# A change to a kernel

A Trainium2 kernel in raw Bass. Each change is traced through the code before it is run; then its result is given, and at the end why.

## The inputs

From the reference program:

~~~python
D_MODEL = 1024
BATCH = 1
SEQ = 512
DEPTH = 1
D_RNN = D_MODEL
RNN_HEADS = 8
RNN_BLOCK = D_RNN // RNN_HEADS
RNN_CONV = 4
RG_C = 8.0
ATT_HEADS = 8
HEAD_DIM = 128
ATT_WIDTH = ATT_HEADS * HEAD_DIM
Q_BLOCK = 128
D_FF = 3 * D_MODEL
FFN_CONV = 3
EPS = 1e-6
IN_SPLITS = (D_RNN, D_RNN, ATT_WIDTH, ATT_WIDTH, ATT_WIDTH, D_MODEL, D_MODEL)
D_IN = sum(IN_SPLITS)
CHUNK = 64
LEFT_CHUNKS = 8
BAND = LEFT_CHUNKS + 1
EPS_2 = 1e-5
D_FF_2 = 2816
SSD_HEADS = 16
SSD_HEAD_DIM = 64
SSD_INNER = SSD_HEADS * SSD_HEAD_DIM
SSD_GROUPS = 2
SSD_STATE = 128
CONV_WIDTH = 4
CONV_DIM = SSD_INNER + 2 * SSD_GROUPS * SSD_STATE
ATT_HEAD_DIM = 64
ATT_INNER = ATT_HEADS * ATT_HEAD_DIM
MAX_REL = 256
MIX_WIDTH = SSD_INNER + ATT_INNER
PROJ_DIM = SSD_INNER + CONV_DIM + SSD_HEADS + 3 * ATT_INNER
_drawn_inputs = setup_inputs
def setup_inputs(seed=0):
    out = dict(first_inputs(seed))
    for name, value in second_inputs(seed + 1).items():
        if name != "x":
            out[name + "_2"] = value
    return out
def setup_inputs(seed=0):
    import zlib
    import numpy as np
    out = dict(_drawn_inputs(seed))
    spreads = {}
    factors = {'conv_b': 4.909,
     'rg_ba': 37.598,
     'rg_bx': 8.0,
     'q_norm_g': 8.0,
     'k_norm_g': 8.0,
     'ffn_conv_b': 8.0,
     'ffn1_norm_2': 7.065,
     'mix_norm_2': 11.895,
     'conv_b_2': 29.282,
     'ssd_norm_2': 121.722,
     'rel_bias_2': 36.23,
     'ffn2_norm_2': 30.112,
     'final_norm_2': 22.394,
     'd_skip_2': 64.0}
    for name, (base, spread) in spreads.items():
        noise = np.random.default_rng([zlib.crc32(name.encode()), seed]).standard_normal(out[name].shape)
        drawn = base * np.exp(spread * noise) if base else spread * noise
        out[name] = __import__('jax').numpy.asarray(drawn.astype(out[name].dtype))
    for name, factor in factors.items():
        out[name] = (out[name] * factor).astype(out[name].dtype)
    return out
~~~

## The kernel

This version passes the check below. Parts that the changes do not touch are left out, as marked.

~~~python
import numpy as np
import concourse.bass as bass
from concourse import mybir
from contextlib import ExitStack
F32 = mybir.dt.float32
F32R = mybir.dt.float32r
BF16 = mybir.dt.bfloat16
ACT = mybir.ActivationFunctionType
ALU = mybir.AluOpType
AX = mybir.AxisListType
P = 128
S = 512
D = 1024
KD = D // P
HEADS = 8
NJ1 = 3 * D // P
NJ2 = 2816 // P
NT = S // P
RING = 4
BLOCKS = 8
UNIT = BLOCKS * P
ARENA_COLS = 26 * S + 264
EPS1 = 1e-6
EPS2 = 1e-5
NEG = -1e30
SEG_OFF = [0, 512, 1024, 896]
SEG_BANK = [(0, 0), (1, 0), (2, 0), (1, 384)]
SEG_W = [S - P * i for i in range(NT)]
BANK_PART = [(0, 512, 0), (1, 512, 512), (2, 256, 1024)]
TRI = 1280
U_ADA = 0
U_HEAD = U_ADA + RING
HEAD_UNITS = 12
U_OUT1 = U_HEAD + HEADS * HEAD_UNITS
U_UP1 = U_OUT1 + 8
U_DN1 = U_UP1 + 2 * NJ1
U_UPA = U_DN1 + 24
U_DNA = U_UPA + 2 * NJ2
U_BC = U_DNA + 24
U_PAIR = U_BC + 5
PAIR_UNITS = 8
U_OUT2 = U_PAIR + 4 * PAIR_UNITS
U_UPB = U_OUT2 + 12
U_DNB = U_UPB + 2 * NJ2
N_UNITS = U_DNB + 24
ADA_FIRST = 16
ADA_BY_PE = (1, 4, 6, 9, 12, 14)
ADA_BY_DVE = tuple(_c for _c in range(ADA_FIRST) if _c not in ADA_BY_PE)
N_FIRST = len(ADA_BY_DVE)
SPLIT_BEFORE = {U_HEAD: 0}
for _from, _to, _n in ((U_HEAD, U_OUT1, 7 * HEADS), (U_OUT1, U_UP1, 8), (U_UP1, U_DN1, 2 * NJ1),
                       (U_DN1, U_UPA, 24), (U_UPA, U_DNA, 2 * NJ2), (U_DNA, U_BC, 24), (U_BC, U_PAIR, 5),
                       (U_PAIR, U_OUT2, 28), (U_OUT2, U_UPB, 12), (U_UPB, U_DNB, 2 * NJ2)):
    SPLIT_BEFORE[_to] = SPLIT_BEFORE[_from] + _n
Q, K, ADA0, V, ADA1, XR, ADA2, YR, ADA3, GA, GATES, GB = range(HEAD_UNITS)
HEAD_SPLIT = {Q: (0, 0), K: (1, 1), V: (2, 0), XR: (3, 1), YR: (4, 0), GA: (5, 1), GB: (6, 0),
              HEAD_UNITS + Q: (7, 0), HEAD_UNITS + K: (8, 1)}
HEAD_ADA = (ADA0, ADA1, ADA2, ADA3)
BIAS = 7
def split_at(base, loc):
    if base == U_HEAD:
        n, slot = HEAD_SPLIT[loc]
        return SPLIT_BEFORE[base] + n, slot
    if base == U_PAIR and loc > BIAS:
        return SPLIT_BEFORE[base] + loc - 1, (base + loc) % 2
    return SPLIT_BEFORE[base] + loc, (base + loc) % 2
def per_iteration(base, stride):
    return 7 if base in (U_HEAD, U_PAIR) else stride
POOL_TILES = 3
POOL_LOW = {8: 0, 24: 3, 32: 6, 40: 9, 48: 12}
LOW = {0: 0, 8: 8, 16: 13, 24: 21, 32: 26, 40: 31, 48: 36}
VEC_SIZES = [("c", 8), ("ada_b", 48), ("norm1_g", 8), ("conv_w", 32), ("conv_b", 8), ("rg_ba", 8),
# ... lines 73 to 76 left out
VEC = {}
# ... lines 78 to 81 left out
N_VEC = _at
def program(nc, xt_in, vec_in, ada_in, stream, out):
    ctx = ExitStack()
    with ctx:
        def sb(name, shape, dt=F32):
            return ctx.enter_context(nc.sbuf_tensor(name, shape, dt))
        def sem(name):
            return ctx.enter_context(nc.semaphore(name))
        XT = sb("XT", [P, KD * S])
        HH = sb("HH", [P, KD * S], F32R)
        HL = sb("HL", [P, KD * S], F32R)
        with ExitStack() as hidden:
            FH = hidden.enter_context(nc.sbuf_tensor("FH", [P, NJ1 * S], F32R))
            FL = hidden.enter_context(nc.sbuf_tensor("FL", [P, NJ1 * S], F32R))
        with ExitStack() as mixers:
            ARENA = mixers.enter_context(nc.sbuf_tensor("ARENA", [P, ARENA_COLS], F32))
            MIX = mixers.enter_context(nc.sbuf_tensor("MIX", [P, KD * S], F32))
            MH = mixers.enter_context(nc.sbuf_tensor("MH", [P, 4 * S], F32R))
            ML = mixers.enter_context(nc.sbuf_tensor("ML", [P, 4 * S], F32R))
            PARTS = mixers.enter_context(nc.sbuf_tensor("PARTS", [P, 2 * TRI], F32R))
        region = ctx.enter_context(nc.sbuf_tensor("region", [P, 2 * NJ1 * S], F32))
        ring = sb("ring", [P, RING, UNIT])
        WH = sb("WH", [P, 2, UNIT], F32R)
        WL = sb("WL", [P, 2, UNIT], F32R)
        vec = sb("vec", [P, N_VEC])
        MOD = sb("MOD", [P, 48])
# ... lines 108 to 115 left out
        ADA = sb("ADA", [P, 4 * P])
# ... lines 117 to 120 left out
        ones = sb("ones", [P, P])
# ... lines 122 to 129 left out
        SS = sb("SS", [P, S])
        SQ = sb("SQ", [P, S])
        RT = sb("RT", [P, S])
        RS = sb("RS", [P, S])
        TG = sb("TG", [P, 2, S])
        CG = sb("CG", [P, 2, S])
        CV = sb("CV", [P, 2, S])
        def arena():
            at = [0]
            def take(n):
                at[0] += n
                assert at[0] <= ARENA_COLS, at[0]
                return ARENA[:, at[0] - n:at[0]]
            return take
        def mixer1_tiles():
            t = arena()
            d = {n: t(S) for n in "QR QSQ KR KSQ RQ RK VT GY SGA SGB XC RG IG AD TH M2 IX HS YA YB".split()}
            d.update(QN=d["QR"], KN=d["KR"], RSQ=d["RQ"], RSK=d["RK"], A2=d["M2"], ML=d["M2"], U=d["IX"])
            d["XR"] = t(S + 4)[:, 0:S + 3]
            d["PH"], d["PL"] = PARTS[:, 0:TRI], PARTS[:, TRI:2 * TRI]
            for n in ("AZ", "AT"):
                d[n] = t(TRI)
            d["EZ"] = d["LP"] = d["PP"] = d["AZ"]
            d["VF"] = d["AZ"][:, 0:S]
            return d
# ... lines 155 to 187 left out
        bank = [ctx.enter_context(nc.psum_tensor(f"bank{b}", [P, S], F32)) for b in range(8)]
        def v(name, k=0, n=1):
            return vec[:, VEC[name] + k:VEC[name] + k + n]
        def vd(name, k):
            return vec[:, bass.ds(k + VEC[name], 1)]
        def tile_of(T, m):
            return T[:, m * S:(m + 1) * S] if isinstance(m, int) else T[:, bass.ds(m * S, S)]
        def first_unit(col):
            return ring[:, col, :] if col < RING else ARENA[:, (col - RING) * UNIT:(col - RING + 1) * UNIT]
        def seg_bank(first, i, lo=0):
            b, c = SEG_BANK[i]
            return bank[first[b]][:, c + lo:c + SEG_W[i]]
# ... lines 200 to 223 left out
        res_done = sem("res_done")
        sq_done = sem("sq_done")
        ss_done = sem("ss_done")
        ss_clear = sem("ss_clear")
        ms_done = sem("ms_done")
        rt_done = sem("rt_done")
        rc_done = sem("rc_done")
        dg_done = sem("dg_done")
        rs_done = sem("rs_done")
        h_mul = sem("h_mul")
        h_add = sem("h_add")
        up_act = sem("up_act")
        ff_done = sem("ff_done")
        N_RES = 6
        names = ("q_evac k_evac v_evac v_tr xr_evac q_ms k_ms rq_done rk_done rsq rsk qn_done kn_done "
                 "gy_done conv_done z_done absz_done ez_done lnp_done p_done ph_done pl_done s_done att_done pv_done "
                 "sga_done sgb_done r_mm i_mm rg_sig ig_sig a_dec th_dec a2_done m2_done mult_done "
                 "ix_done u_done scan_done ya_done yb_done mix_done").split()
        q = {n: sem("m1_" + n) for n in names}
        cgv_act = sem("cgv_act")
        cg_dve = sem("cg_dve")
        cv_dve = sem("cv_dve")
        names = ("bc_conv bc_tap bc_silu dt_z dt_abs dt_exp dt_ln dt_sp dt_la cs_done tr_dt tr_evac "
                 "g_mm g_evac g_mask xs_conv xs_tap xs_silu xs_tr xd_done sel_done csb_done "
                 "dd_done ed_done mm_done y_mm y_skip z_silu yz_done yss_done qk_evac v_evac v_tr pv_mm "
                 "s_mm s_add s_max s_neg s_exp s_rec s_nrm t_mm t_evac o_high o_low "
                 "yms yrt yrc ydg yrs ynorm").split()
        r = {n: sem("m2_" + n) for n in names}
        block = ctx.enter_context(nc.Block())
        @block.sync
        def _(sp):
            sp.dma_start(vec[:, :], vec_in).then_inc(vec_in_s, 16)
            for u in range(RING):
                sp.dma_start(ring[:, u, :], stream[u]).then_inc(arrived[u], 16)
            for i in range((ADA_FIRST - RING) // 2):
                if i == 1:
                    sp.dma_start(XT[:, :], xt_in).then_inc(x_in_s, 16)
                two = slice(2 * i * UNIT, 2 * (i + 1) * UNIT)
                sp.dma_start(ARENA[:, two], ada_in[:, two]).then_inc(ada_arrived[i], 16)
            def next_unit(base, loc, i, stride):
                u = base + loc + RING
                src = stream[u] if isinstance(i, int) else stream[bass.ds(i * stride + u, 1)].rearrange("a p n -> (a p) n")
                sp.dma_start(ring[:, u % RING, :], src).then_inc(arrived[u % RING], 16)
            def after_split(base, loc, i=0, stride=0):
                sp.wait_ge(w_low, i * per_iteration(base, stride) + (split_at(base, loc)[0] + 1))
                next_unit(base, loc, i, stride)
            def all_split(base, units, body=4):
                with sp.Fori(0, units // body) as i:
                    for j in range(body):
                        after_split(base, j, i, body)
            for col in range(RING):
                if col in ADA_BY_DVE:
                    sp.wait_ge(ada_mul, ADA_BY_DVE.index(col) + 1)
                else:
                    sp.wait_ge(unit_done, col + 1)
                next_unit(U_ADA, col, 0, 0)
            with sp.Fori(0, HEADS) as h:
# ... lines 281 to 300 left out
            for k in range(0, KD, 2):
                sp.wait_ge(h_mul, 8 * (N_RES - 1) + k + 2)
                sp.dma_start(out[:, k * S:(k + 2) * S], XT[:, k * S:(k + 2) * S]).then_inc(out_s, 16)
            sp.wait_ge(out_s, 16 * KD // 2)
        @block.gpsimd
        def _(pool):
            n = [0]
            def step(ins):
                n[0] += 1
                ins.then_inc(pool_step, 1)
                pool.wait_ge(pool_step, n[0])
            def keep(t, cmp, fill, pattern, mult, base=0):
                step(nc.gpsimd.affine_select(out=t, in_=t, compare_op=cmp, fill=fill, base=base,
                                             pattern=pattern, channel_multiplier=mult))
# ... lines 315 to 330 left out
            def split(base, loc, n, i=0, stride=0, per=0):
                u = base + loc
                slot = split_at(base, loc)[1]
                pool.wait_ge(w_high, i * per + (n + 1))
                nc.gpsimd.tensor_tensor(WL[:, slot, :], ring[:, u % RING, :], WH[:, slot, :].bitcast(F32),
                                        ALU.subtract).then_inc(w_low, 1)
            def split_units(first, end):
                start = U_OUT1 if first < U_PAIR else U_OUT2
                loops = (end - first) // 4
                if loops > 1:
                    with pool.Fori(0, loops) as i:
                        for j in range(4):
                            split(start, first - start + j, SPLIT_BEFORE[start] + first - start + j, i, 4, 4)
                else:
                    loops = 0
                for u in range(first + 4 * loops, end):
                    split(start, u - start, SPLIT_BEFORE[start] + u - start)
            def lows(before):
                for k in range(POOL_TILES):
                    pool.wait_ge(h_high, before + k + 1)
                    nc.gpsimd.tensor_tensor(tile_of(HL, k), tile_of(MIX, k), tile_of(HH, k).bitcast(F32),
                                            ALU.subtract).then_inc(pool_low, 1)
# ... lines 353 to 365 left out
            GS = mixer2_tiles()["GS"]
# ... lines 367 to 388 left out
        def _(pe):
            mm = nc.tensor.matmul
            def unit_wait(base, loc, i=0, stride=0):
                u = base + loc
                pe.wait_ge(arrived[u % RING], 16 * (u // RING + 1) + i * (16 * (stride // RING)))
            def blk(base, loc, b, n=1):
                return ring[:, (base + loc) % RING, b * P:(b + n) * P]
            def part(W, base, loc, b):
                return W[:, split_at(base, loc)[1], b * P:(b + 1) * P]
            def split_wait(base, loc, i=0, per=0):
                pe.wait_ge(w_low, i * per + (split_at(base, loc)[0] + 1))
            def low_wait(before, k):
                if before in POOL_LOW and k < POOL_TILES:
                    pe.wait_ge(pool_low, POOL_LOW[before] + k + 1)
                else:
                    pe.wait_ge(h_low, LOW[before] + k + 1 - (POOL_TILES if before in POOL_LOW else 0))
            def product(out_ap, base, loc, xh, xl, n, start=True, stop=True, ready=None):
                for k in range(n):
                    if ready is not None:
                        pe.wait_ge(h_high, ready + k + 1)
                    mm(out_ap, part(WL, base, loc, k), xh(k), start=(start and k == 0), stop=False)
                    mm(out_ap, part(WH, base, loc, k), xh(k), start=False, stop=False)
                for k in range(n):
                    if ready is not None:
                        low_wait(ready, k)
                    last = mm(out_ap, part(WH, base, loc, k), xl(k), start=False, stop=(stop and k == n - 1))
                return last
            def project(out_ap, base, loc, i=0, stride=0, ready=None):
                split_wait(base, loc, i, per_iteration(base, stride))
                product(out_ap, base, loc, lambda k: tile_of(HH, k), lambda k: tile_of(HL, k), KD,
                        ready=ready).then_inc(unit_done, 1)
            def token_sums(b):
                for t in range(NT):
                    last = mm(bank[b][:, t:t + 1], SS[:, t * P:(t + 1) * P], ones[:, 0:1], start=True, stop=True)
                return last
            def spread(b):
                return mm(bank[b][:, :], ones[:, :], RT[:, :], start=True, stop=True)
            def sum_squares(n):
                pe.wait_ge(ss_done, 8 * (n + 1))
                token_sums(7).then_inc(ms_done, 1)
                pe.wait_ge(dg_done, n + 1)
                spread(7).then_inc(rs_done, 1)
            def ada(col, n, i=0, per=0):
                pe.wait_ge(ada_sum, i * per + (n + 1))
                mm(bank[6][:, bass.ds(col, 1)], ADA[:, (n % 4) * P:(n % 4 + 1) * P], ones[:, 0:1],
                   start=True, stop=True).then_inc(unit_done, 1)
            pe.wait_ge(consts, 1)
            pe.wait_ge(vec_in_s, 16)
            for col in range(ADA_FIRST):
                if col in ADA_BY_DVE:
                    n = ADA_BY_DVE.index(col)
                    pe.wait_ge(ada_sum, n + 1)
                    last = mm(bank[6][:, col:col + 1], ADA[:, (n % 4) * P:(n % 4 + 1) * P], ones[:, 0:1], start=True, stop=True)
                else:
                    if col < RING:
                        unit_wait(U_ADA, col)
                    else:
                        pe.wait_ge(ada_arrived[(col - RING) // 2], 16)
                    for k in range(KD):
                        last = mm(bank[6][:, col:col + 1], first_unit(col)[:, k * P:(k + 1) * P], v("c", k),
                                  start=(k == 0), stop=(k == KD - 1))
                last.then_inc(unit_done if col < RING else ada_col, 1)
                if col == 10:
                    pe.wait_ge(sum0_done, KD - 1)
                    token_sums(7).then_inc(ms_done, 1)
            pe.wait_ge(dg_done, 1)
            spread(7).then_inc(rs_done, 1)
            M = mixer1_tiles()
            def head_q(h, ready):
                project(bank[0][:, :], U_HEAD, Q, h, HEAD_UNITS, ready=ready)
            def head_rest(h):
                def proj(b, loc):
                    project(bank[b][:, :], U_HEAD, loc, h, HEAD_UNITS)
                pe.wait_ge(q["rg_sig"], h + 1)
                proj(1, K)
# ... lines 464 to 467 left out
                pe.wait_ge(q["q_evac"], 2 * h + 2)
                mm(bank[0][:, :], ones[:, :], M["QSQ"], start=True, stop=True).then_inc(q["q_ms"], 1)
                pe.wait_ge(q["k_evac"], 2 * h + 2)
                mm(bank[1][:, :], ones[:, :], M["KSQ"], start=True, stop=True).then_inc(q["k_ms"], 1)
                pe.wait_ge(q["yb_done"], h + 1)
                proj(7, XR)
# ... lines 474 to 494 left out
                pe.wait_ge(q["rk_done"], h + 1)
                mm(bank[1][:, :], blk(U_HEAD, GATES, 0), M["XC"], start=True, stop=True).then_inc(q["r_mm"], 1)
                pe.wait_ge(q["gy_done"], h + 1)
                mm(bank[5][:, :], blk(U_HEAD, GATES, 1), M["XC"], start=True, stop=True).then_inc(unit_done, 1)
                pe.wait_ge(q["rq_done"], h + 1)
                proj(0, GB)
# ... lines 501 to 511 left out
            def head_out(h):
                pe.wait_ge(q["att_done"], 3 * h + 3)
                pe.wait_ge(q["sga_done"], h + 1)
                for i in range(NT):
                    last = mm(bank[7][:, i * P:S], M["VT"][:, i * P:(i + 1) * P],
                              M["AT"][:, SEG_OFF[i]:SEG_OFF[i] + SEG_W[i]], start=(i == 0), stop=(i == NT - 1))
                last.then_inc(q["pv_done"], 1)
# ... lines 519 to 530 left out
            def ffn(u_up, u_dn, nj, before, n_res, conv, ready):
                with pe.Fori(0, nj // 2) as i:
                    for jl in range(2):
                        if conv:
                            pe.wait_ge(cg_dve, i * 4 + (2 * jl + 2))
                        else:
                            pe.wait_ge(up_act, i * 2 + (before + jl + 1))
                        project(bank[2 * jl][:, :], u_up, 2 * jl, i, 4, ready=None if jl else ready)
                        if conv:
                            pe.wait_ge(cv_dve, i * 4 + (2 * jl + 2))
                        else:
                            pe.wait_ge(ff_done, i * 2 + (before + jl + 1))
                        project(bank[2 * jl + 1][:, :], u_up, 2 * jl + 1, i, 4)
                with pe.Fori(0, 2) as i:
                    for m in range(4):
                        pe.wait_ge(res_done, i * 4 + (8 * n_res + m - 3))
                        for n in range(3):
                            if m == 0:
                                pe.wait_ge(ff_done, 2 + before + min((n + 1) * BLOCKS, nj))
                            split_wait(u_dn, 3 * m + n, i, 12)
                            product(bank[4 + m][:, :], u_dn, 3 * m + n,
                                    lambda k: tile_of(FH, n * BLOCKS + k), lambda k: tile_of(FL, n * BLOCKS + k),
                                    min(BLOCKS, nj - n * BLOCKS), n == 0, n == 2).then_inc(unit_done, 1)
# ... lines 554 to 558 left out
            N = mixer2_tiles()
# ... lines 560 to 563 left out
            def g_product(g):
                for i in (0, 1, 3, 2):
                    last = mm(seg_bank((0, 1, 2), i), N["BT"][:, g * S + i * P:g * S + (i + 1) * P],
                              N["CT"][:, g * S + i * P:(g + 1) * S], start=(i != 3), stop=True, skip_group_check=True)
                last.then_inc(r["g_mm"], 1)
# ... lines 569 to 584 left out
            def pair(t, is_last):
                def proj(b, loc):
                    project(bank[b][:, :], U_PAIR, loc, t, PAIR_UNITS)
                def source_rows(a, b):
                    pe.wait_ge(r["xs_silu"], 2 * t + a + 1)
                    for i in range(NT):
                        last = nc.tensor.transpose(bank[b][:, i * P:(i + 1) * P], N["XS"][a][:, i * P:(i + 1) * P], ident[:, :])
                    last.then_inc(r["xs_tr"], 1)
                def spread_cs(a, hh, b):
                    pe.wait_ge(r["sel_done"], 4 * t + 2 * a + hh + 1)
                    pe.wait_ge(r["cs_done"], 3)
                    mm(bank[b][:, :], N["SELH"][:, hh * P:(hh + 1) * P], N["CSH"], start=True, stop=False)
                    mm(bank[b][:, :], N["SELH"][:, hh * P:(hh + 1) * P], N["CSL"], start=False, stop=True).then_inc(r["csb_done"], 1)
                def head_y(a, hh, b):
                    pe.wait_ge(r["mm_done"], 4 * t + 2 * a + hh + 1)
                    for i in range(NT):
                        last = mm(bank[b][hh * 64:(hh + 1) * 64, i * P:S], N["XD"][a][:, i * P + hh * 64:i * P + (hh + 1) * 64],
                                  N[f"ED{hh}"][:, SEG_OFF[i]:SEG_OFF[i] + SEG_W[i]], start=(i == 0), stop=(i == NT - 1))
                    last.then_inc(r["y_mm"], 1)
# ... lines 604 to 615 left out
                def turn(hh):
                    pe.wait_ge(r["s_nrm"], 8 * t + 4 * hh + 4)
                    for j in range(NT):
                        for i in range(j, NT):
                            b, c = SEG_BANK[j]
                            b = (5, 6, 0)[b]
                            at = SEG_OFF[3 - i] + j * P
                            last = nc.tensor.transpose(bank[b][:, c + (i - j) * P:c + (i - j + 1) * P],
                                                       N["SC"][:, at:at + P], ident[:, :])
                    last.then_inc(r["t_mm"], 1)
                def values(hh):
                    pe.wait_ge(r["t_evac"], 6 * t + 3 * hh + 6)
                    for j in range(NT):
                        last = mm(bank[7][hh * 64:(hh + 1) * 64, j * P:S], N["V2"][:, j * P + hh * 64:j * P + (hh + 1) * 64],
                                  N["PT"][:, SEG_OFF[j]:SEG_OFF[j] + SEG_W[j]], start=(j == 0), stop=(j == NT - 1))
                    last.then_inc(r["pv_mm"], 1)
# ... lines 632 to 663 left out
                if is_last:
                    pe.wait_ge(r["yss_done"], 8)
                    token_sums(4).then_inc(r["yms"], 1)
                    turn(1)
                    pe.wait_ge(r["ydg"], 1)
                    spread(4).then_inc(r["yrs"], 1)
                else:
                    proj(3, 8)
# ... lines 672 to 698 left out
                        last.then_inc(unit_done, 1)
                    elif k == 11:
                        last.then_inc(r["yms"], 1)
            sum_squares(4)
            ffn(U_UPB, U_DNB, NJ2, NJ1 + NJ2, 5, False, 48)
            sum_squares(5)
        @block.scalar
        def _(act):
            A = nc.scalar.activation
            def norm(n, eps):
                A(sqrt_scratch[:, :], one[:, :], ACT.Sqrt)
                act.wait_ge(ms_done, n + 1)
                A(RS[:, 0:NT], bank[7][:, 0:NT], ACT.Sqrt, bias=eps[:, :], scale=1.0 / D).then_inc(rt_done, 1)
            def weight_high(base, loc, i=0, stride=0):
                u = base + loc
                act.wait_ge(arrived[u % RING], i * (16 * (stride // RING)) + 16 * (u // RING + 1))
                A(WH[:, split_at(base, loc)[1], :], ring[:, u % RING, :], ACT.Copy).then_inc(w_high, 1)
            def weights_only(base, units, body=4):
                with act.Fori(0, units // body) as i:
                    for j in range(body):
                        act.wait_ge(unit_done, i * body + (base + j + 1))
                        weight_high(base, j + 2, i, body)
            def high(n, col=None):
                for k in range(KD):
                    act.wait_ge(h_mul, 8 * n + k + 1)
                    if col is None:
                        A(tile_of(HH, k), tile_of(MIX, k), ACT.Copy).then_inc(h_high, 1)
                    else:
                        A(tile_of(HH, k), tile_of(MIX, k), ACT.Identity, bias=MOD[:, col + k:col + k + 1]).then_inc(h_high, 1)
            def high_of_mix(done, before):
                for k in range(KD):
                    act.wait_ge(done, before + k + 1)
                    A(tile_of(HH, k), tile_of(MIX, k), ACT.Copy).then_inc(h_high, 1)
            for s_, by in ((up_act, 2), (q["rg_sig"], 1), (q["ig_sig"], 1), (r["t_evac"], 3)):
                act.sem_inc(s_, by)
# ... lines 734 to 737 left out
            act.wait_ge(prep_a, 1)
            A(lam_t[:, 8:16], lam_t[:, 0:8], ACT.Exp, scale=-1.0).then_inc(prep_a, 1)
            act.wait_ge(prep_a, 2)
            A(lam_t[:, 16:24], lam_t[:, 8:16], ACT.Ln, bias=one[:, :]).then_inc(prep_a, 1)
            A(aneg[:, :], v("a_log_2"), ACT.Exp).then_inc(prep_a, 1)
            act.wait_ge(consts, 1)
# ... lines 744 to 746 left out
            for k in range(KD):
                A(tile_of(MIX, k), tile_of(XT, k), ACT.Square).then_inc(sq0_done, 1)
            norm(0, eps1)
            weight_high(U_HEAD, 0)
# ... lines 751 to 753 left out
            M = mixer1_tiles()
            with act.Fori(0, HEADS) as h:
                def finished(loc):
                    act.wait_ge(unit_done, h * HEAD_UNITS + (U_HEAD + loc + 1))
# ... lines 758 to 768 left out
                act.wait_ge(q["q_ms"], h + 1)
                A(M["RQ"], bank[0][:, :], ACT.Sqrt, bias=eps1[:, :], scale=1.0 / P).then_inc(q["rq_done"], 1)
                act.wait_ge(q["k_ms"], h + 1)
                A(M["RK"], bank[1][:, :], ACT.Sqrt, bias=eps1[:, :], scale=1.0 / P).then_inc(q["rk_done"], 1)
                finished(XR)
                A(M["XR"][:, 3:3 + S], bank[7][:, :], ACT.Copy).then_inc(q["xr_evac"], 1)
# ... lines 775 to 783 left out
                act.wait_ge(q["absz_done"], 3 * h + 3)
                A(M["EZ"], M["AZ"], ACT.Exp, scale=-1.0).then_inc(q["ez_done"], 1)
                act.wait_ge(q["ez_done"], h + 1)
                A(M["LP"], M["EZ"], ACT.Ln, bias=one[:, :]).then_inc(q["lnp_done"], 1)
                finished(GA)
                A(M["SGA"], bank[7][:, :], ACT.Sigmoid).then_inc(q["sga_done"], 1)
                act.wait_ge(q["r_mm"], h + 1)
                A(M["RG"], bank[1][:, :], ACT.Sigmoid, bias=vd("rg_ba", h)).then_inc(q["rg_sig"], 1)
                finished(GATES)
                A(M["IG"], bank[5][:, :], ACT.Sigmoid, bias=vd("rg_bx", h)).then_inc(q["ig_sig"], 1)
                act.wait_ge(q["rg_sig"], h + 2)
                A(M["TH"], M["RG"], ACT.Tanh, scale=nc8[:, bass.ds(h, 1)]).then_inc(q["th_dec"], 1)
# ... lines 796 to 828 left out
            def ffn(u_up, before):
                with act.Fori(0, NJ2 // 2) as i:
                    for jl in range(2):
                        act.wait_ge(unit_done, i * 4 + (u_up + 2 * jl + 1))
                        weight_high(u_up, 2 * jl + 2, i, 4)
                        act.wait_ge(ff_done, i * 2 + (before + jl + 1))
                        A(TG[:, jl, :], bank[2 * jl][:, :], ACT.Silu).then_inc(up_act, 1)
                        act.wait_ge(unit_done, i * 4 + (u_up + 2 * jl + 2))
                        weight_high(u_up, 2 * jl + 3, i, 4)
                        act.wait_ge(f_tmp, i * 2 + (before + jl + 1))
                        A(tile_of(FH, i * 2 + jl), TG[:, jl, :], ACT.Copy).then_inc(f_high, 1)
# ... lines 840 to 843 left out
            N = mixer2_tiles()
            for n in range(4):
# ... lines 846 to 852 left out
                T = N["BT"] if n < 2 else N["CT"]
# ... lines 854 to 863 left out
            def conv(a, b, loc, t, it=0):
                act.wait_ge(unit_done, it * PAIR_UNITS + (U_PAIR + loc + 1))
                weight_high(U_PAIR, loc + 2, it, PAIR_UNITS)
                act.wait_ge(r["y_skip"], 2 * t + a + 1)
                A(N["XS"][a], bank[b][:, :], ACT.Identity, bias=vd("conv_b_2", t + 4 * a),
                  scale=vd("conv_w_2", t + (3 * 12 + 4 * a))).then_inc(r["xs_conv"], 1)
            def silu(a, t):
                act.wait_ge(r["xs_tap"], 6 * t + 3 * a + 3)
                A(N["XS"][a], N["XS"][a], ACT.Silu).then_inc(r["xs_silu"], 1)
            def silu_z(a, b, t):
                act.wait_ge(r["yz_done"], 2 * t + a + 1)
                A(N["ZS"][a], bank[b][:, :], ACT.Silu).then_inc(r["z_silu"], 1)
            def g_evac(g):
                act.wait_ge(r["g_mm"], g + 1)
                for b, w, at in BANK_PART:
                    A(N["GS"][:, g * TRI + at:g * TRI + at + w], bank[b][:, 0:w], ACT.Copy).then_inc(r["g_evac"], 1)
# ... lines 880 to 890 left out
            def next_q(loc, it=0):
                act.wait_ge(unit_done, it * PAIR_UNITS + (U_PAIR + loc + 1))
                weight_high(U_PAIR, loc + 2, it, PAIR_UNITS)
                A(N["Q2"], bank[4][:, :], ACT.Copy, scale=0.125).then_inc(r["qk_evac"], 1)
            next_q(2)
            def pair(t, is_last):
                def finished(loc):
                    act.wait_ge(unit_done, t * PAIR_UNITS + (U_PAIR + loc + 1))
                def decay(a, hh):
                    act.wait_ge(r["dd_done"], 16 * t + 8 * a + 4 * hh + 4)
                    A(N[f"ED{hh}"], N[f"ED{hh}"], ACT.Exp).then_inc(r["ed_done"], 1)
                def soften(hh):
                    act.wait_ge(r["s_neg"], 2 * t + hh + 1)
                    for i in range(NT):
                        at, w = SEG_OFF[3 - i], (i + 1) * P
                        A(N["SC"][:, at:at + w], N["SC"][:, at:at + w], ACT.Exp, bias=N["nmx"][:, i:i + 1],
                          accum_out=N["sm"][:, i:i + 1]).then_inc(r["s_exp"], 1)
                def turned(hh):
                    act.wait_ge(r["t_mm"], 2 * t + hh + 1)
                    for b, w, at in BANK_PART:
                        A(N["PT"][:, at:at + w], bank[(5, 6, 0)[b]][:, 0:w], ACT.Copy).then_inc(r["t_evac"], 1)
# ... lines 912 to 931 left out
                if is_last:
                    act.wait_ge(r["yms"], 1)
                    A(RS[:, 0:NT], bank[4][:, 0:NT], ACT.Sqrt, bias=eps2[:, :], scale=1.0 / D).then_inc(r["yrt"], 1)
                    turned(1)
                else:
# ... lines 937 to 943 left out
                act.wait_ge(r["pv_mm"], 2 * t + 2)
                A(tile_of(MH, t), bank[7][:, :], ACT.Copy).then_inc(r["o_high"], 1)
            with act.Fori(0, 3) as t:
                pair(t, False)
# ... lines 948 to 961 left out
        def _(dve):
            V = nc.vector
            TT = V.tensor_tensor
            def STT(out_ap, in0, scalar, in1, op0, op1):
                return V.scalar_tensor_tensor(out=out_ap, in0=in0, scalar=scalar, in1=in1, op0=op0, op1=op1)
            def clear_ss(n):
                V.memset(SS[:, :], 0.0).then_inc(ss_clear, 1)
                dve.wait_ge(ss_clear, n)
            def squares(x, at, sem_ss=ss_done):
                dve.wait_ge(sem_ss, at)
                TT(SQ[:, :], x, x, ALU.mult).then_inc(sq_done, 1)
            def low(k, before, x, shift=None):
                dve.wait_ge(h_high, before + k + 1)
                high = tile_of(HH, k).bitcast(F32)
                if shift is None:
                    TT(tile_of(HL, k), x, high, ALU.subtract).then_inc(h_low, 1)
                else:
                    STT(tile_of(HL, k), x, shift(k), high, ALU.add, ALU.subtract).then_inc(h_low, 1)
            def inverse_diagonal(recip_done, count, diag_done):
                V.reciprocal(RS[:, NT:2 * NT], RS[:, 0:NT]).then_inc(recip_done, 1)
                dve.wait_ge(recip_done, count)
                TT(RT[:, :].rearrange("p (i m) -> p i m", m=P), ident[:, :].unsqueeze(1).to_broadcast([P, NT, P]),
                   RS[:, NT:2 * NT].unsqueeze(2).to_broadcast([P, NT, P]), ALU.mult).then_inc(diag_done, 1)
            def inverse(n):
                dve.wait_ge(rt_done, n + 1)
                inverse_diagonal(rc_done, n + 1, dg_done)
            def norm(n, gain, before, shift=None):
                if n:
                    inverse(n)
                dve.wait_ge(rs_done, n + 1)
                for k in range(KD):
                    STT(tile_of(MIX, k), tile_of(XT, k), gain(k), bank[7][:, :], ALU.mult, ALU.mult).then_inc(h_mul, 1)
                for k in range(POOL_TILES if before in POOL_LOW else 0, KD):
                    low(k, before, tile_of(MIX, k), shift)
            def low_of_mix(before):
                for k in range(POOL_TILES, KD):
                    low(k, before, tile_of(MIX, k))
            def residual(n, first_unit, per, gate, banks, one_more=None):
                clear_ss(CLEAR[n])
                with dve.Fori(0, 2) as i:
                    for m in range(4):
                        dve.wait_ge(unit_done, i * (4 * per) + (first_unit + per * (m + 1)))
                        x = tile_of(XT, i * 4 + m)
                        g = gate(i * 4 + m)
                        STT(x, bank[banks + m][:, :], g, x, ALU.mult, ALU.add).then_inc(res_done, 1)
                        dve.wait_ge(res_done, i * 4 + (8 * n + m + 1))
                        TT(SQ[:, :], x, x, ALU.mult).then_inc(sq_done, 1)
                        dve.wait_ge(sq_done, i * 4 + (SQ_BEFORE[n] + m + 1))
                        TT(SS[:, :], SS[:, :], SQ[:, :], ALU.add).then_inc(ss_done, 1)
                        dve.wait_ge(ss_done, i * 4 + (8 * n + m + 1))
            CLEAR = [0, 1, 2, 3, 5, 6]
            SQ_BEFORE = [0, 8, 16, 24, 40, 48]
            for s_, by in ((ff_done, 2), (cg_dve, 4), (cv_dve, 4), (q["yb_done"], 1), (r["y_skip"], 2), (r["yz_done"], 2), (r["xd_done"], 1),
                          (r["o_low"], 1)):
                dve.sem_inc(s_, by)
            M = mixer1_tiles()
            V.memset(eps1[:, :], EPS1)
            V.memset(eps2[:, :], EPS2)
            V.memset(zero[:, :], 0.0)
            V.memset(one[:, :], 1.0).then_inc(prep_v, 1)
            for s_ in (res_done, sq_done, ss_done):
                dve.sem_inc(s_, 8)
            dve.wait_ge(vec_in_s, 16)
            def ada(unit, n, i=0, per=0):
                TT(TG[:, :, :].rearrange("p a n -> p (a n)").rearrange("p (k m) -> p k m", m=P),
                   unit.rearrange("p (k m) -> p k m", m=P),
                   v("c", 0, KD).unsqueeze(2).to_broadcast([P, KD, P]), ALU.mult).then_inc(ada_mul, 1)
                dve.wait_ge(ada_mul, i * per + (n + 1))
                V.tensor_reduce(ADA[:, (n % 4) * P:(n % 4 + 1) * P],
                                TG[:, :, :].rearrange("p a n -> p (a n)").rearrange("p (k m) -> p m k", m=P),
                                AX.X, ALU.add).then_inc(ada_sum, 1)
                dve.wait_ge(ada_sum, i * per + (n + 1))
            for n, col in enumerate(ADA_BY_DVE):
# ... lines 1035 to 1040 left out
                if col < RING:
                    dve.wait_ge(arrived[col], 16)
                else:
                    dve.wait_ge(ada_arrived[(col - RING) // 2], 16)
                ada(first_unit(col), n)
            dve.wait_ge(prep_a, 4)
# ... lines 1047 to 1059 left out
            dve.wait_ge(mod_done, 1)
            STT(G1[:, :], MOD[:, 8:16], one[:, :], v("norm1_g", 0, KD), ALU.add, ALU.mult).then_inc(prep_v, 1)
            dve.wait_ge(prep_v, 8)
            norm(0, lambda k: G1[:, k:k + 1], 0, lambda k: MOD[:, k:k + 1])
            with dve.Fori(0, HEADS) as h:
                def head_ada(j):
                    u = U_HEAD + HEAD_ADA[j]
                    dve.wait_ge(arrived[u % RING], h * (16 * (HEAD_UNITS // RING)) + 16 * (u // RING + 1))
                    ada(ring[:, u % RING, :], N_FIRST + j, h, 4)
# ... lines 1069 to 1072 left out
                dve.wait_ge(q["rsq"], h + 1)
                STT(M["QN"], M["QR"], qg[:, :], M["RSQ"], ALU.mult, ALU.mult).then_inc(q["qn_done"], 1)
                dve.wait_ge(q["rk_done"], h + 1)
                V.reciprocal(M["RSK"], M["RK"]).then_inc(q["rsk"], 1)
                dve.wait_ge(q["rsk"], h + 1)
                STT(M["KN"], M["KR"], v("k_norm_g"), M["RSK"], ALU.mult, ALU.mult).then_inc(q["kn_done"], 1)
                dve.wait_ge(q["xr_evac"], h + 1)
                V.tensor_scalar(M["XC"], M["XR"][:, 0:S], vd("conv_w", h), vd("conv_b", h), ALU.mult, ALU.add).then_inc(q["conv_done"], 1)
                for k in range(1, 4):
                    dve.wait_ge(q["conv_done"], 4 * h + k)
                    STT(M["XC"], M["XR"][:, k:k + S], vd("conv_w", h + 8 * k), M["XC"], ALU.mult, ALU.add).then_inc(q["conv_done"], 1)
                dve.wait_ge(q["lnp_done"], h + 1)
                for b, w, at in BANK_PART:
                    STT(M["PP"][:, at:at + w], bank[2 + b][:, 0:w], zero[:, :], M["LP"][:, at:at + w], ALU.max, ALU.add).then_inc(q["p_done"], 1)
                dve.wait_ge(q["ph_done"], h + 1)
                TT(M["PL"], M["PP"], M["PH"].bitcast(F32), ALU.subtract).then_inc(q["pl_done"], 1)
# ... lines 1089 to 1093 left out
                dve.wait_ge(q["a2_done"], h + 1)
                STT(M["M2"], M["A2"], one[:, :], M["TH"], ALU.add, ALU.mult).then_inc(q["m2_done"], 1)
                dve.wait_ge(q["conv_done"], 4 * h + 4)
                dve.wait_ge(q["ig_sig"], h + 2)
# ... lines 1098 to 1138 left out
            def ffn(u_up, before):
                with dve.Fori(0, NJ2 // 2) as i:
                    for jl in range(2):
                        dve.wait_ge(unit_done, i * 4 + (u_up + 2 * jl + 2))
                        dve.wait_ge(up_act, i * 2 + (2 + before + jl + 1))
                        TT(TG[:, jl, :], TG[:, jl, :], bank[2 * jl + 1][:, :], ALU.mult).then_inc(f_tmp, 1)
                        dve.wait_ge(f_high, i * 2 + (before + jl + 1))
                        TT(tile_of(FL, i * 2 + jl), TG[:, jl, :], tile_of(FH, i * 2 + jl).bitcast(F32), ALU.subtract).then_inc(ff_done, 1)
# ... lines 1147 to 1149 left out
            N = mixer2_tiles()
# ... lines 1151 to 1166 left out
            def taps(a, b, t):
                dve.wait_ge(r["xs_conv"], 2 * t + a + 1)
                for k in (1, 2, 3):
                    STT(N["XS"][a][:, k:S], bank[b][:, 0:S - k], vd("conv_w_2", t + ((3 - k) * 12 + 4 * a)),
                        N["XS"][a][:, k:S], ALU.mult, ALU.add).then_inc(r["xs_tap"], 1)
                    dve.wait_ge(r["xs_tap"], 6 * t + 3 * a + k)
            def select(a, hh, t, reused=True):
                if reused:
                    dve.wait_ge(r["csb_done"], 4 * t + 2 * a + hh - 1)
                V.tensor_copy(N["SELH"][:, hh * P:(hh + 1) * P],
                              ident[:, bass.ds(t * 2 + (8 * a + hh), 1)].to_broadcast([P, P])).then_inc(r["sel_done"], 1)
# ... lines 1178 to 1183 left out
            def pair(t, is_last):
                def with_dt(a, b):
                    dve.wait_ge(r["xs_tr"], 2 * t + a + 1)
                    dtt = N["DTT"].rearrange("p (i h) -> p i h", h=16)[:, :, bass.ds(t * 2 + 8 * a, 2)]
                    TT(N["XD"][a].rearrange("p (i h c) -> p i h c", i=NT, h=2),
                       bank[b][:, :].rearrange("p (i h c) -> p i h c", i=NT, h=2),
                       dtt.unsqueeze(3).to_broadcast([P, NT, 2, 64]), ALU.mult).then_inc(r["xd_done"], 1)
                def distance(a, hh, b):
                    n = 4 * t + 2 * a + hh
                    dve.wait_ge(r["csb_done"], n + 1)
                    for i in range(NT):
                        V.tensor_scalar(N[f"ED{hh}"][:, SEG_OFF[i]:SEG_OFF[i] + SEG_W[i]], bank[b][:, i * P:S],
                                        N["CST"][:, bass.ds(t * 2 + (i * 16 + 8 * a + hh), 1)], 0.0,
                                        ALU.subtract, ALU.min).then_inc(r["dd_done"], 1)
                def times_g(a, hh):
                    dve.wait_ge(r["ed_done"], 4 * t + 2 * a + hh + 1)
                    dve.wait_ge(r["g_mask"], 4 * a + 4)
                    TT(N[f"ED{hh}"], N[f"ED{hh}"], N["GS"][:, a * TRI:(a + 1) * TRI], ALU.mult).then_inc(r["mm_done"], 1)
                def skip(a):
                    n = 2 * t + a
                    dve.wait_ge(r["y_mm"], 2 * n + 2)
                    dve.wait_ge(r["xs_silu"], n + 1)
                    STT(N["YY"], N["XS"][a], vd("d_skip_2", t + 4 * a), bank[2][:, :], ALU.mult, ALU.add).then_inc(r["y_skip"], 1)
                def gate(a):
                    n = 2 * t + a
                    dve.wait_ge(r["y_skip"], n + 3)
                    dve.wait_ge(r["z_silu"], n + 1)
                    y = tile_of(MIX, t + 4 * a)
                    TT(y, N["YY"], N["ZS"][a], ALU.mult).then_inc(r["yz_done"], 1)
                    dve.wait_ge(r["yz_done"], n + 3)
                    TT(SQ[:, :], y, y, ALU.mult).then_inc(sq_done, 1)
                    dve.wait_ge(sq_done, n + 33)
                    TT(SS[:, :], SS[:, :], SQ[:, :], ALU.add).then_inc(r["yss_done"], 1)
                    dve.wait_ge(r["yss_done"], n + 1)
                def biased_max(hh):
# ... lines 1219 to 1233 left out
                def normalise(hh):
                    dve.wait_ge(r["s_exp"], 8 * t + 4 * hh + 4)
                    V.reciprocal(N["rsm"], N["sm"]).then_inc(r["s_rec"], 1)
                    dve.wait_ge(r["s_rec"], 2 * t + hh + 1)
                    for i in range(NT):
                        at, w = SEG_OFF[3 - i], (i + 1) * P
                        V.tensor_scalar(N["SC"][:, at:at + w], N["SC"][:, at:at + w], N["rsm"][:, i:i + 1], None,
                                        ALU.mult).then_inc(r["s_nrm"], 1)
# ... lines 1242 to 1265 left out
                def ssd_norm(tiles):
                    for k in tiles:
                        STT(tile_of(MIX, k), tile_of(MIX, k), v("ssd_norm_2", k), bank[4][:, :], ALU.mult, ALU.mult).then_inc(r["ynorm"], 1)
                if is_last:
                    dve.wait_ge(r["yrt"], 1)
# ... lines 1271 to 1275 left out
                dve.wait_ge(r["o_high"], t + 1)
                TT(tile_of(ML, t), bank[7][:, :], tile_of(MH, t).bitcast(F32), ALU.subtract).then_inc(r["o_low"], 1)
                if is_last:
                    ssd_norm(range(2, KD))
            with dve.Fori(0, 3) as t:
                pair(t, False)
            pair(3, True)
            low_of_mix(40)
            clear_ss(CLEAR[4])
            for m in range(KD):
                if m % 2:
                    dve.wait_ge(unit_done, U_OUT2 + 12 * (m + 1) // BLOCKS)
                else:
                    dve.wait_ge(r["yms"], m // 2 + 2)
                x = tile_of(XT, m)
                STT(x, bank[m % 4][:, :], one[:, :], x, ALU.mult, ALU.add).then_inc(res_done, 1)
                dve.wait_ge(res_done, 8 * 4 + m + 1)
                TT(SQ[:, :], x, x, ALU.mult).then_inc(sq_done, 1)
                dve.wait_ge(sq_done, SQ_BEFORE[4] + m + 1)
                TT(SS[:, :], SS[:, :], SQ[:, :], ALU.add).then_inc(ss_done, 1)
                dve.wait_ge(ss_done, 8 * 4 + m + 1)
            norm(4, lambda k: v("ffn2_norm_2", k), 48)
            ffn(U_UPB, NJ1 + NJ2)
            residual(5, U_DNB, 3, lambda m: 0.5, 4)
            inverse(5)
            dve.wait_ge(rs_done, 6)
            for k in range(KD):
                STT(tile_of(XT, k), tile_of(XT, k), v("final_norm_2", k), bank[7][:, :], ALU.mult, ALU.mult).then_inc(h_mul, 1)
def _blocks(w):
    k, m = w.shape
    return w.reshape(k // P, P, m // P, P).transpose(2, 0, 1, 3).reshape(-1, P, P)
def _units(blocks):
    pad = -len(blocks) % BLOCKS
    if pad:
        blocks = np.concatenate([blocks, np.zeros((pad, P, P), np.float32)])
    return blocks.reshape(-1, BLOCKS, P, P).transpose(0, 2, 1, 3).reshape(-1, P, UNIT)
def _down(w, nj):
    b = _blocks(w).reshape(KD, nj, P, P)
    full = np.zeros((KD, 3 * BLOCKS, P, P), np.float32)
    full[:, :nj] = b
    return _units(full.reshape(-1, P, P))
# ... lines 1317 to 1337 left out
    def ffn2(n):
        both = np.stack([_units(_blocks(w[f"ffn{n}_w_gate_2"])), _units(_blocks(w[f"ffn{n}_w_up_2"]))], 1)
        return [both.reshape(-1, P, UNIT), _down(w[f"ffn{n}_w_down_2"], NJ2)]
# ... lines 1341 to 1348 left out
    bias = w["rel_bias_2"][:, rel]
# ... lines 1350 to 1358 left out
    def cols(x):
        return x.reshape(-1, P).T
# ... lines 1361 to 1368 left out
def kernel(**inputs):
    import concourse.bacc as _bacc
    from concourse.bass_utils import run_bass_kernel_spmd as _run
    arrays = lay_out(inputs)
    nc = _bacc.Bacc("TRN2", target_bir_lowering=False, num_devices=1)
    args = [nc.dram_tensor("in_" + n, a.shape, F32, kind="ExternalInput").ap() for n, a in arrays.items()]
    out = nc.dram_tensor("result", (P, KD * S), F32, kind="ExternalOutput").ap()
    program(nc, *args, out)
    got = _run(nc, [{"in_" + n: a for n, a in arrays.items()}], core_ids=[0]).results[0]["result"]
    return np.ascontiguousarray(got.reshape(P, KD, S).transpose(2, 1, 0).reshape(1, S, D))
~~~

## The check

Each version is built for the chip and then run in the instruction-level simulator with its race detector on. The run must end, and the outputs must be finite and agree with the reference within bounds. A version can fail by a data race, a semaphore race, a deadlock, NaN or inf, wrong values, a read of memory that it has not written, or a refusal by the build. The simulator fills memory that was never written with NaN and refuses most reads of bytes that still belong to an earlier tile.

## Change 1, to the kernel above

~~~diff
--- before.py
+++ after.py
@@ -44,7 +44,7 @@
 U_DNB = U_UPB + 2 * NJ2
 N_UNITS = U_DNB + 24
 ADA_FIRST = 16
-ADA_BY_PE = (1, 4, 6, 9, 12, 14)
+ADA_BY_PE = (1, 4, 7, 10, 13)
 ADA_BY_DVE = tuple(_c for _c in range(ADA_FIRST) if _c not in ADA_BY_PE)
 N_FIRST = len(ADA_BY_DVE)
 SPLIT_BEFORE = {U_HEAD: 0}
@@ -235,6 +235,9 @@
         up_act = sem("up_act")
         ff_done = sem("ff_done")
         N_RES = 6
+        SUM_BANK = [7, 7, 3, 3, 7, 3]
+        SQ_BEFORE = [0, 8, 16, 24, 40, 48]
+        SS_BEFORE = [0] + [8 + 6 * n for n in range(N_RES - 1)]
         names = ("q_evac k_evac v_evac v_tr xr_evac q_ms k_ms rq_done rk_done rsq rsk qn_done kn_done "
                  "gy_done conv_done z_done absz_done ez_done lnp_done p_done ph_done pl_done s_done att_done pv_done "
                  "sga_done sgb_done r_mm i_mm rg_sig ig_sig a_dec th_dec a2_done m2_done mult_done "
@@ -256,7 +259,7 @@
             for u in range(RING):
                 sp.dma_start(ring[:, u, :], stream[u]).then_inc(arrived[u], 16)
             for i in range((ADA_FIRST - RING) // 2):
-                if i == 1:
+                if i == 3:
                     sp.dma_start(XT[:, :], xt_in).then_inc(x_in_s, 16)
                 two = slice(2 * i * UNIT, 2 * (i + 1) * UNIT)
                 sp.dma_start(ARENA[:, two], ada_in[:, two]).then_inc(ada_arrived[i], 16)
@@ -424,10 +427,16 @@
             def spread(b):
                 return mm(bank[b][:, :], ones[:, :], RT[:, :], start=True, stop=True)
             def sum_squares(n):
-                pe.wait_ge(ss_done, 8 * (n + 1))
-                token_sums(7).then_inc(ms_done, 1)
+                pe.wait_ge(ss_done, SS_BEFORE[n] + 6)
+                for i, T in enumerate((SS[:, :], CG[:, 0, :], CG[:, 1, :])):
+                    if i:
+                        pe.wait_ge(sq_done, SQ_BEFORE[n] + 4 * i)
+                    for t in range(NT):
+                        last = mm(bank[SUM_BANK[n]][:, t:t + 1], T[:, t * P:(t + 1) * P], ones[:, 0:1],
+                                  start=(i == 0 and t == 0), stop=(i == 2), skip_group_check=True)
+                last.then_inc(ms_done, 1)
                 pe.wait_ge(dg_done, n + 1)
-                spread(7).then_inc(rs_done, 1)
+                spread(SUM_BANK[n]).then_inc(rs_done, 1)
             def ada(col, n, i=0, per=0):
                 pe.wait_ge(ada_sum, i * per + (n + 1))
                 mm(bank[6][:, bass.ds(col, 1)], ADA[:, (n % 4) * P:(n % 4 + 1) * P], ones[:, 0:1],
@@ -448,7 +457,7 @@
                         last = mm(bank[6][:, col:col + 1], first_unit(col)[:, k * P:(k + 1) * P], v("c", k),
                                   start=(k == 0), stop=(k == KD - 1))
                 last.then_inc(unit_done if col < RING else ada_col, 1)
-                if col == 10:
+                if col == 12:
                     pe.wait_ge(sum0_done, KD - 1)
                     token_sums(7).then_inc(ms_done, 1)
             pe.wait_ge(dg_done, 1)
@@ -708,7 +717,7 @@
             def norm(n, eps):
                 A(sqrt_scratch[:, :], one[:, :], ACT.Sqrt)
                 act.wait_ge(ms_done, n + 1)
-                A(RS[:, 0:NT], bank[7][:, 0:NT], ACT.Sqrt, bias=eps[:, :], scale=1.0 / D).then_inc(rt_done, 1)
+                A(RS[:, 0:NT], bank[SUM_BANK[n]][:, 0:NT], ACT.Sqrt, bias=eps[:, :], scale=1.0 / D).then_inc(rt_done, 1)
             def weight_high(base, loc, i=0, stride=0):
                 u = base + loc
                 act.wait_ge(arrived[u % RING], i * (16 * (stride // RING)) + 16 * (u // RING + 1))
@@ -990,7 +999,7 @@
                     inverse(n)
                 dve.wait_ge(rs_done, n + 1)
                 for k in range(KD):
-                    STT(tile_of(MIX, k), tile_of(XT, k), gain(k), bank[7][:, :], ALU.mult, ALU.mult).then_inc(h_mul, 1)
+                    STT(tile_of(MIX, k), tile_of(XT, k), gain(k), bank[SUM_BANK[n]][:, :], ALU.mult, ALU.mult).then_inc(h_mul, 1)
                 for k in range(POOL_TILES if before in POOL_LOW else 0, KD):
                     low(k, before, tile_of(MIX, k), shift)
             def low_of_mix(before):
@@ -1005,12 +1014,15 @@
                         g = gate(i * 4 + m)
                         STT(x, bank[banks + m][:, :], g, x, ALU.mult, ALU.add).then_inc(res_done, 1)
                         dve.wait_ge(res_done, i * 4 + (8 * n + m + 1))
+                        if m == 3:
+                            TT(CG[:, i, :] if isinstance(i, int) else CG[:, bass.ds(i, 1), :].rearrange("p a n -> p (a n)"),
+                               x, x, ALU.mult).then_inc(sq_done, 1)
+                            continue
                         TT(SQ[:, :], x, x, ALU.mult).then_inc(sq_done, 1)
                         dve.wait_ge(sq_done, i * 4 + (SQ_BEFORE[n] + m + 1))
                         TT(SS[:, :], SS[:, :], SQ[:, :], ALU.add).then_inc(ss_done, 1)
-                        dve.wait_ge(ss_done, i * 4 + (8 * n + m + 1))
+                        dve.wait_ge(ss_done, i * 3 + (SS_BEFORE[n] + m + 1))
             CLEAR = [0, 1, 2, 3, 5, 6]
-            SQ_BEFORE = [0, 8, 16, 24, 40, 48]
             for s_, by in ((ff_done, 2), (cg_dve, 4), (cv_dve, 4), (q["yb_done"], 1), (r["y_skip"], 2), (r["yz_done"], 2), (r["xd_done"], 1),
                           (r["o_low"], 1)):
                 dve.sem_inc(s_, by)
@@ -1290,17 +1302,20 @@
                 x = tile_of(XT, m)
                 STT(x, bank[m % 4][:, :], one[:, :], x, ALU.mult, ALU.add).then_inc(res_done, 1)
                 dve.wait_ge(res_done, 8 * 4 + m + 1)
+                if m % 4 == 3:
+                    TT(CG[:, m // 4, :], x, x, ALU.mult).then_inc(sq_done, 1)
+                    continue
                 TT(SQ[:, :], x, x, ALU.mult).then_inc(sq_done, 1)
                 dve.wait_ge(sq_done, SQ_BEFORE[4] + m + 1)
                 TT(SS[:, :], SS[:, :], SQ[:, :], ALU.add).then_inc(ss_done, 1)
-                dve.wait_ge(ss_done, 8 * 4 + m + 1)
+                dve.wait_ge(ss_done, SS_BEFORE[4] + m + 1 - m // 4)
             norm(4, lambda k: v("ffn2_norm_2", k), 48)
             ffn(U_UPB, NJ1 + NJ2)
             residual(5, U_DNB, 3, lambda m: 0.5, 4)
             inverse(5)
             dve.wait_ge(rs_done, 6)
             for k in range(KD):
-                STT(tile_of(XT, k), tile_of(XT, k), v("final_norm_2", k), bank[7][:, :], ALU.mult, ALU.mult).then_inc(h_mul, 1)
+                STT(tile_of(XT, k), tile_of(XT, k), v("final_norm_2", k), bank[SUM_BANK[5]][:, :], ALU.mult, ALU.mult).then_inc(h_mul, 1)
 def _blocks(w):
     k, m = w.shape
     return w.reshape(k // P, P, m // P, P).transpose(2, 0, 1, 3).reshape(-1, P, P)
~~~

### Trace

1. The hunks in order.
 - `ADA_BY_PE` becomes (1,4,7,10,13), so `N_FIRST` goes from 10 to 11.
 - `SUM_BANK`, `SQ_BEFORE` and `SS_BEFORE` become names of `program`.
 - The `XT` load moves to i == 3 on the sync queue.
 - `sum_squares` sums three sources (`SS`, `CG` 0, `CG` 1) into `SUM_BANK[n]`, waiting on `ss_done` and `sq_done`.
 - `token_sums(7)` for norm 0 moves from column 10 to column 12.
 - ACT's `norm`, DVE's `norm` and the final norm read `SUM_BANK[n]`.
 - `residual` and the out2 loop square every fourth tile into `CG` and skip its add, so `ss_done` rises 6 per residual.
 - The DVE-local `SQ_BEFORE` goes.

2. First-column split. DVE's columns are 0,2,3,5,6,8,9,11,12,14,15. Columns 0, 2, 3 keep indices 0, 1, 2, so sync's `ada_mul` waits for the ring are unchanged. Every column increments once: 4 on `unit_done` and 12 on `ada_col`, as before. PE waits `ada_sum` n+1 in DVE's own order. The head products use `N_FIRST + j` with slot n % 4 and four per head, so the slots rotate consistently. The guard for slot reuse in the first loop (lines 1035 to 1040) and PE's `ada(...)` call in `head_rest` are left out.

3. Does the wait after column 12 close a cycle? PE stops at `sum0_done` after reading columns 0 to 12. DVE still has columns 14 (n=9) and 15 (n=10), whose slots were last used by n=5 (column 8) and n=6 (column 9). PE has already read both. Even if the squares are summed by DVE after its loop, DVE can reach them. The `XT` load at i == 3 is issued without any wait, and the loop has six trips, so it is issued once. No cycle shows.

4. Semaphore counts. `ss_done` starts at 8 by `dve.sem_inc(s_, 8)`, and `SS_BEFORE` is [0,8,14,20,26,32]. In residual 1, i=0 waits for 9, 10, 11, and i=1 waits for `3+8+m+1` = 12, 13, 14. PE waits for 14. The out2 loop has `26+m+1-m//4`: 27, 28, 29 at m=0..2 and 30, 31, 32 at m=4..6. Residual 5 gives 33 to 38, and PE waits for 38. All agree.

5. `sq_done` still rises at every m. At i=1, m=0 the wait is SQ_BEFORE+5, which includes the `CG` square at i=0, m=3. PE's waits are SQ_BEFORE+4 and +8, reached exactly by the two `CG` writes. The jump from 24 to 40 covers residual 3 (to 32) and the eight gates (33 to 40). All these increments are on DVE, whose queue the Trainium skill's PSUM page calls strict FIFO. So +8 means that `CG[:, 1, :]` is written.

6. `SQ` and `SS` reuse. `SQ` is rewritten at i=1, m=0; its last reader is the add of m=2, and DVE waited for that on `ss_done`. `SS` is final at the sixth add, the one PE waits for. The m=3 square reads `x` only after `dve.wait_ge(res_done, ...)`.

7. PE now starts before the eighth tile's residual. At i=1, m=3 the residual still reads `bank[banks + 3]` while PE may already write column sums. Does that meet the same bank? Residual 5 passes banks = 4, hence bank 7, and the sums go to bank 3. The down products of `ffn` write `bank[4 + m]`, so residuals 2 and 3 follow the same layout, with sums in bank 3. Out2 reads `bank[m % 4]`, so m=7 reads bank 3 while the sums go to bank 7. All disjoint.

8. Residual 1 sums in bank 7. The call that gives its banks is left out, as is PE's out1 loop. With banks 0 to 3 it is disjoint. With 4 to 7 the sums would race with the m=3 read. The printed lines do not settle this; the table's 7 for n=1 and 4 against 3 for the others fits 0 to 3.

9. Is bank 3 free when the sums start? Up products of jl=1 write it. The down products wait `ff_done >= 2 + before + min(...)`, which ends at 2+before+nj. In the plain `ffn`, DVE reads `bank[2 * jl + 1]` into `TG` before its `ff_done` increment, so bank 3 is drained. For the convolved one, the `cv_dve` wait names the drain and the result also reaches `ff_done`; its body is left out.

10. Is bank 3 rewritten while norm 2 still reads it? The next `ffn` projects first into bank 0 with `ready`, and waits `h_high` for all eight tiles. Each `h_high` follows its `h_mul`, the last of which is the eighth read of bank 3. Bank 3 is projected only at jl=1, after that. After norm 3 the first mixer-2 projection is left out (lines 560 to 563). If it targeted bank 3 it would collide with tile reads 1 to 7; nothing printed says so. Norm 5 is followed by no PE write.

11. Accumulation bits. Only i=0, t=0 has `start`. By the Trainium skill's PSUM page, that clears the written bits of the whole bank over the quadrants written. With 128 output partitions that is all four. Columns 1 to 3 then find clear bits and overwrite; at i=1 and i=2 all four columns add. No other group is open in that bank. `spread` starts afresh after `dg_done`, which follows ACT's read through `rt_done`.

12. `CG` ownership. It is float32 and [P, 2, S], so slices [128,128] against `ones[:, 0:1]` are legal. The write with `bass.ds(i, 1)` and the rearrange gives [P, 512], matching `x`. Users in the convolved `ffn` start after PE's later projections, hence after PE's reads of `CG`. The next writes, in residual 2, follow `unit_done` of down products that waited for the whole `ff_done`. Between sums, `rs_done` orders PE's reads before DVE's next `CG` write. Every `CG` byte read is written in the same residual.

13. Scope. `SQ_BEFORE` is still visible to DVE's closures as an outer name. `continue` acts on the Python `for m`, inside the `Fori` body, so emission is sound.

14. Weighing: counts, bits, `CG` lifetime and the printed bank choices all close. The riskiest new access is PE's early write of the sum bank while the eighth tile's residual still reads its own bank. It is closed by `SUM_BANK = [7, 7, 3, 3, 7, 3]` against `bank[4 + m]` and `bank[m % 4]`, apart from residual 1 and the first mixer-2 projection, whose banks are unprinted. The forecast is a pass.

Verdict before the run: it passes the check (chance of passing: 83 in 100).

### Result

The version passed the check.

## Why change 1 passed

A near version failed with a data race:

~~~text
PsumBankConflict: PSUM bank conflict (core 0): DVE READ(bank7) and the earlier PE WRITE(bank7) both use PSUM bank 7, partitions 0-31, and nothing orders them: the earlier instruction is PE instruction #3693 and engine DVE is only synchronized with PE instructions through #3685.
Prior Instruction I-2038 :  PE Matmult out=[dt.float32@bank7_set+3:[[512, 128], [1, 1]]] in=[dt.float32@ones_set:[[128, 128], [1, 1]], dt.float32@CG_set+384:[[1024, 128], [1, 128]]] start_tensor_calc=False stop_tensor_calc=False tile_size=(128, 128) tile_position=(0, 0) 
[cut]
~~~

From that version to this one:

~~~diff
--- before.py
+++ after.py
@@ -236,4 +236,5 @@
         ff_done = sem("ff_done")
         N_RES = 6
+        SUM_BANK = [7, 7, 3, 3, 7, 3]
         SQ_BEFORE = [0, 8, 16, 24, 40, 48]
         SS_BEFORE = [0] + [8 + 6 * n for n in range(N_RES - 1)]
@@ -432,9 +433,9 @@
                         pe.wait_ge(sq_done, SQ_BEFORE[n] + 4 * i)
                     for t in range(NT):
-                        last = mm(bank[7][:, t:t + 1], T[:, t * P:(t + 1) * P], ones[:, 0:1],
+                        last = mm(bank[SUM_BANK[n]][:, t:t + 1], T[:, t * P:(t + 1) * P], ones[:, 0:1],
                                   start=(i == 0 and t == 0), stop=(i == 2), skip_group_check=True)
                 last.then_inc(ms_done, 1)
                 pe.wait_ge(dg_done, n + 1)
-                spread(7).then_inc(rs_done, 1)
+                spread(SUM_BANK[n]).then_inc(rs_done, 1)
             def ada(col, n, i=0, per=0):
                 pe.wait_ge(ada_sum, i * per + (n + 1))
@@ -717,5 +718,5 @@
                 A(sqrt_scratch[:, :], one[:, :], ACT.Sqrt)
                 act.wait_ge(ms_done, n + 1)
-                A(RS[:, 0:NT], bank[7][:, 0:NT], ACT.Sqrt, bias=eps[:, :], scale=1.0 / D).then_inc(rt_done, 1)
+                A(RS[:, 0:NT], bank[SUM_BANK[n]][:, 0:NT], ACT.Sqrt, bias=eps[:, :], scale=1.0 / D).then_inc(rt_done, 1)
             def weight_high(base, loc, i=0, stride=0):
                 u = base + loc
@@ -999,5 +1000,5 @@
                 dve.wait_ge(rs_done, n + 1)
                 for k in range(KD):
-                    STT(tile_of(MIX, k), tile_of(XT, k), gain(k), bank[7][:, :], ALU.mult, ALU.mult).then_inc(h_mul, 1)
+                    STT(tile_of(MIX, k), tile_of(XT, k), gain(k), bank[SUM_BANK[n]][:, :], ALU.mult, ALU.mult).then_inc(h_mul, 1)
                 for k in range(POOL_TILES if before in POOL_LOW else 0, KD):
                     low(k, before, tile_of(MIX, k), shift)
@@ -1315,5 +1316,5 @@
             dve.wait_ge(rs_done, 6)
             for k in range(KD):
-                STT(tile_of(XT, k), tile_of(XT, k), v("final_norm_2", k), bank[7][:, :], ALU.mult, ALU.mult).then_inc(h_mul, 1)
+                STT(tile_of(XT, k), tile_of(XT, k), v("final_norm_2", k), bank[SUM_BANK[5]][:, :], ALU.mult, ALU.mult).then_inc(h_mul, 1)
 def _blocks(w):
     k, m = w.shape
~~~

The easiest break is PE's early start. `pe.wait_ge(ss_done, SS_BEFORE[n] + 6)` is met before the residual's last tile, and the `CG` square raises only `sq_done`. So PE may write column sums while DVE still executes `STT(x, bank[banks + m][:, :], g, x, ...)` at i=1, m=3. With `banks` = 4, as in `residual(5, U_DNB, 3, lambda m: 0.5, 4)`, that read is in bank 7.

The near version summed into `bank[7][:, t:t + 1]`. Its message names a PE write to bank 7 from `CG_set+384`, unordered with a DVE read of bank 7. The offset 384 is `CG[:, 0, :]` at t=3, thus the middle source, whose wait is only `SQ_BEFORE[n] + 4`. The residual is not named; likely the last tile's read in one of the residuals with `banks` = 4.

`SUM_BANK = [7, 7, 3, 3, 7, 3]` separates them: bank 3 after down products into `bank[4 + m]`, bank 7 after out2, which reads `bank[m % 4]`. ACT's square root and the DVE norms follow the same table.

The rule is the message's, and the Trainium skill's PSUM page agrees: two engines must not use one bank and quadrant at once, even at different columns.

On a chip. No chip run of this version is shown, and a pass in the simulator leaves that open.

The trace in hindsight. Step 7 decided it: it asked whether PE's sums meet the bank of the eighth tile's read, and found bank 7 against bank 3. Steps 9 to 11 close bank 3's draining, its next writes as far as printed, and the single `start`. 

The pass settles, for the simulator, the doubts left on unprinted lines: residual 1's banks in step 8, the convolved `ffn` in steps 9 and 12, the first mixer-2 projection in step 10, and the slot guard and head calls in steps 2 and 3. Step 8's reading of the table was a guess about unprinted lines.

To carry over. When a reduction on PE is allowed to start before the last tile of a residual is done, check the PSUM bank it writes against the bank that last tile is still read from, whatever the columns.
